# A change to a kernel

A Trainium2 kernel in Tile. Each change is traced through the code before it is run; then its result is given, and at the end why.

## The inputs

From the reference program:

~~~python
D_MODEL = 1024
BATCH = 1
SEQ = 1024
DEPTH = 1
CHUNK = 64
PLE_DIM = 256
HG_HEADS = 4
HG_DK = 128
HG_DV = (D_MODEL // 2) // HG_HEADS
HG_WIDTH = HG_HEADS * HG_DV
ML_HEADS = 4
ML_DV = (D_MODEL // 2) // ML_HEADS
ML_DQK = ML_DV // 2
ML_WIDTH = ML_HEADS * ML_DV
MIX_WIDTH = HG_WIDTH + ML_WIDTH
CONV_K = 4
D_FF = ((8 * D_MODEL + 3 * 256 - 1) // (3 * 256)) * 256
ALPHA = float((2 * DEPTH) ** 0.25)
BETA = float((8 * DEPTH) ** -0.25)
LN_EPS = 1e-5
RMS_EPS = 1e-6
ML_I_BIAS = -2.0
ML_F_BIAS_LO = 3.0
ML_F_BIAS_HI = 6.0
PROJ_SIZES = (
    HG_HEADS * HG_DK,
    HG_HEADS * HG_DK,
    HG_WIDTH,
    HG_WIDTH,
    ML_HEADS * ML_DQK,
    ML_HEADS * ML_DQK,
    ML_WIDTH,
    ML_WIDTH,
    ML_HEADS,
    ML_HEADS,
)
PROJ_WIDTH = sum(PROJ_SIZES)
kernel_name = "hymba_hgrn2_mlstm_deepnorm_block"
_first_inputs = setup_inputs
_narrow_inputs = setup_inputs
~~~

The reference program's inputs, by name, type and shape:

~~~text
x: float32 [1, 1024, 1024]
p: float32 [1, 1, 1024, 256]
w_in: float32 [1, 1024, 3592]
b_in: float32 [1, 3592]
hg_lb_logits: float32 [2, 512]
ml_conv_w: float32 [1, 4, 512]
ml_conv_b: float32 [1, 512]
hg_norm_g: float32 [1, 512]
ml_norm_g: float32 [1, 512]
w_out: float32 [1, 1024, 1024]
ln1_g: float32 [1, 1024]
ln1_b: float32 [1, 1024]
w_ffn_gate: float32 [1, 1024, 2816]
w_ffn_up: float32 [1, 1024, 2816]
w_ffn_down: float32 [1, 2816, 1024]
ln2_g: float32 [1, 1024]
ln2_b: float32 [1, 1024]
ple_w_proj: float32 [1, 256, 1024]
ple_w_gate: float32 [1, 1024, 1024]
ple_b_gate: float32 [1, 1024]
~~~

## The kernel

This version passes the check below.

~~~python
from contextlib import ExitStack
import numpy as np
import concourse.bass as bass
import concourse.tile as tile
from concourse import mybir
from concourse._compat import with_exitstack
F32 = mybir.dt.float32
F32R = mybir.dt.float32r
U8 = mybir.dt.uint8
AF = mybir.ActivationFunctionType
OP = mybir.AluOpType
AX = mybir.AxisListType
PSUM = bass.MemoryType.PSUM
DRAM = bass.MemoryType.DRAM
P = 128
S = 1024
D = 1024
NC = 8
KT = 8
DFF = 2816
NF = DFF // P
HB = 512
LEVELS = (1, 2, 4, 8, 16, 32, 64)
ALPHA = 2.0 ** 0.25
LN_EPS = 1e-5
RMS_EPS = 1e-6
NEG = -1e30
class Ctx:
    pass
@with_exitstack
def block_kernel(ctx, tc, a, out):
    g = Ctx()
    g.tc, g.nc, g.a, g.out = tc, tc.nc, a, out
    nc = tc.nc
    g.act, g.dve, g.pool, g.pe, g.sp = nc.scalar, nc.vector, nc.gpsimd, nc.tensor, nc.sync
    consts = ctx.enter_context(tc.tile_pool(name="consts", bufs=1))
    dram = ctx.enter_context(tc.tile_pool(name="dram", bufs=1, space=DRAM))
    xt = ctx.enter_context(tc.tile_pool(name="xt", bufs=4))
    mp = ctx.enter_context(tc.tile_pool(name="mp", bufs=16))
    g.hv_d = dram.tile([NC, P, 512], F32, name="hv_d")
    g.mv_d = dram.tile([NC, P, 512], F32, name="mv_d")
    g.mq_d = dram.tile([NC, P, 4, P], F32, name="mq_d")
    g.x1_d = dram.tile([NC, P, D], F32, name="x1_d")
    g.pp_d = dram.tile([NC, P, D], F32, name="pp_d")
    g.h_d = dram.tile([NF, P, S], F32, name="h_d")
    def const(name, p_=consts):
        t = p_.tile(list(a[name].shape), F32, name="c_" + name, bufs=1)
        g.sp.dma_start(t, a[name])
        return t
    def big(name):
        return xt.tile([P, KT, HB], F32R, tag="big", bufs=4, name=name)
    def mtile(name):
        return mp.tile([P, HB], F32, tag="m", bufs=16, name=name)
    def split(hi, lo, raw):
        g.act.copy(hi, raw)
        g.dve.tensor_sub(lo, raw, hi.bitcast(F32))
    def mm3(acc, lhs, rhs, first, last):
        (lh, ll), (rh, rl) = lhs, rhs
        g.pe.matmul(acc, lh, rh, start=first, stop=False)
        g.pe.matmul(acc, lh, rl, start=False, stop=False)
        g.pe.matmul(acc, ll, rh, start=False, stop=last)
    def weights(pool_, width, nraw, nhl):
        def wtile(src, n=1024):
            raw = pool_.tile([P, width], F32, name="wraw", bufs=nraw)
            g.sp.dma_start(raw[:, :n], src)
            hi = pool_.tile([P, width], F32R, name="whi", bufs=nhl)
            lo = pool_.tile([P, width], F32R, name="wlo", bufs=nhl)
            split(hi[:, :n], lo[:, :n], raw[:, :n])
            return hi, lo
        return wtile
    def bcast(nm, p_, n=D):
        t = p_.tile([P, n], F32, name="b_" + nm, bufs=1)
        g.sp.dma_start(t, bass.AP(tensor=a[nm].tensor, offset=a[nm].offset, ap=[[0, P], [1, n]]))
        return t
    g.const, g.big, g.mtile, g.split, g.mm3, g.weights, g.bcast = const, big, mtile, split, mm3, weights, bcast
    g.ident = const("ident")
    g.ln1c = const("ln1c")
    g.m8 = consts.tile([P, 8], F32)
    g.dve.memset(g.m8, -0.5)
    def ln_rows(y, p_):
        st = p_.tile([P, 2, 6], F32, name="st6")
        for s in range(2):
            g.dve.bn_stats(st[:, s], y[:, s * HB:(s + 1) * HB])
        mv = p_.tile([P, 2], F32, name="mvs")
        g.dve.bn_aggr(mv, st)
        ve = p_.tile([P, 1], F32, name="ve")
        g.dve.tensor_scalar(ve, mv[:, 1:2], LN_EPS, None, op0=OP.add)
        rs = p_.tile([P, 1], F32, name="rsd")
        g.pool.tensor_tensor(rs, ve, g.m8[:, :1], op=OP.pow)
        g.dve.tensor_scalar(y, y, mv[:, 0:1], rs, op0=OP.subtract, op1=OP.mult)
    g.ln_rows = ln_rows
    g.mix = {}
    with tc.tile_pool(name="wp", bufs=3) as wp:
        g.wp = wp
        g.wtile = weights(wp, 1056, 2, 3)
        with ExitStack() as es:
            mixers(g, es)
        with ExitStack() as es:
            out_proj(g, es)
    with ExitStack() as es:
        ffn_up(g, es)
    with ExitStack() as es:
        ffn_down(g, es)
def mixers(g, es):
    a, act, dve, pool, pe, sp = g.a, g.act, g.dve, g.pool, g.pe, g.sp
    wtile, mm3, split, mtile = g.wtile, g.mm3, g.split, g.mtile
    ident = g.ident
    kc = es.enter_context(g.tc.tile_pool(name="kc", bufs=1))
    mx = es.enter_context(g.tc.tile_pool(name="mx", bufs=2))
    ps = es.enter_context(g.tc.tile_pool(name="psA", bufs=1, space=PSUM))
    def bank(tag, shape, name):
        return ps.tile(shape, F32, tag=tag, bufs={"ft": 2, "hg": 3, "ml": 3}[tag], name=name)
    xh, xl = [], []
    for b in range(2):
        xh.append(g.big("xh"))
        xl.append(g.big("xl"))
    def load_x(k):
        for b in range(2):
            raw = mtile("xraw")
            act.dma_start(raw, a["xT"][:, k, b * HB:(b + 1) * HB])
            split(xh[b][:, k], xl[b][:, k], raw)
    mvg = [wtile(a["wt0"][:, kk], 1056) for kk in range(2)]
    gts = kc.tile([P, NC, 8], F32)
    accs = [bank(("ft", "ft", "hg", "hg", "hg", "ml", "ml", "ml")[t], [P, 512], f"tok{t}") for t in range(NC)]
    def xs(t, k):
        tt = slice((t % 4) * P, (t % 4 + 1) * P)
        return xh[t // 4][:, k, tt], xl[t // 4][:, k, tt]
    def ws(hl, k, n):
        return tuple(w[:, (k % 4) * n:(k % 4 + 1) * n] for w in hl[k // 4])
    for k in range(KT):
        load_x(k)
        for t in range(NC):
            mm3(accs[t][:, :264], xs(t, k), ws(mvg, k, 264), k == 0, k == KT - 1)
    btok = g.bcast("btok", kc, 1032)
    fbias = g.const("fbias", kc)
    lbl = g.const("lbl", kc)
    convw = g.const("convw", kc)
    convb = g.const("convb", kc)
    normg = g.const("normg", kc)
    causal = g.const("causal", kc)
    eye4 = g.const("eye4", kc)
    def stage(nm):
        return mx.tile([P, HB], F32, name="st", bufs=2)
    def put_tok(c, acc, off, n, dst):
        vs = stage("vs")
        dve.tensor_add(vs[:, :n], acc[:, :n], btok[:, off:off + n])
        if n == 264:
            dve.tensor_copy(gts[:, c], vs[:, 256:264])
        act.dma_start(dst, vs[:, 0:256])
    for t in range(NC):
        put_tok(t, accs[t], 0, 264, g.mv_d[t, :, 0:256])
    def tok_group(nm, off, dst, d0):
        hl = [wtile(a[nm][:, kk], 1024) for kk in range(2)]
        for t in range(NC):
            acc = bank("ft", [P, 512], "ft")
            for k in range(KT):
                mm3(acc[:, :256], xs(t, k), ws(hl, k, 256), k == 0, k == KT - 1)
            put_tok(t, acc, off, 256, dst[t, :, d0:d0 + 256])
    def f_tile(i, evac):
        hi, lo = (t[:, :1024].rearrange("p (k f) -> p k f", k=KT) for t in wtile(a["wf"][i]))
        for b in range(2):
            acc = bank("ft", [P, 512], "ft")
            for k in range(KT):
                mm3(acc, (hi[:, k], lo[:, k]), (xh[b][:, k], xl[b][:, k]), k == 0, k == KT - 1)
            evac(b, acc)
    tok_group("wt1", 264, g.mv_d, 256)
    sm = {}
    for nm in ("ab", "en", "u1", "cr", "lf", "ig"):
        sm[nm] = kc.tile([P, NC, 4], F32, name="gp_" + nm)
    z = gts[:, :, 4:8]
    ab, en, u1, cr = sm["ab"], sm["en"], sm["u1"], sm["cr"]
    dve.scalar_tensor_tensor(ab, z, -1.0, z, op0=OP.mult, op1=OP.max)
    act.activation(en, ab, AF.Exp, scale=-1.0)
    dve.tensor_scalar(u1, en, 1.0, None, op0=OP.add)
    act.activation(ab, u1, AF.Ln)
    dve.scalar_tensor_tensor(cr, u1, -1.0, en, op0=OP.add, op1=OP.subtract)
    dve.reciprocal(u1, u1)
    dve.tensor_mul(cr, cr, u1)
    dve.tensor_sub(ab, ab, cr)
    dve.scalar_tensor_tensor(sm["lf"], z, 0.0, ab, op0=OP.min, op1=OP.subtract)
    dve.tensor_copy(sm["ig"], gts[:, :, 0:4])
    nfb = kc.tile([P, 4], F32)
    dve.tensor_scalar(nfb, fbias[:, 0:4], -1.0, None, op0=OP.mult)
    lb = kc.tile([P, 4], F32)
    omlb = kc.tile([P, 4], F32)
    le = kc.tile([P, 4, 2], F32)
    lm = kc.tile([P, 4], F32)
    dve.tensor_max(lm, lbl[:, :, 0], lbl[:, :, 1])
    for r in range(2):
        dve.tensor_sub(le[:, :, r], lbl[:, :, r], lm)
    act.activation(le, le, AF.Exp)
    dve.tensor_add(lm, le[:, :, 0], le[:, :, 1])
    dve.reciprocal(lm, lm)
    dve.tensor_mul(lb, le[:, :, 0], lm)
    dve.tensor_mul(omlb, le[:, :, 1], lm)
    for j in range(4):
        up = mx.tile([P, 3 + S], F32, name="upad", bufs=1)
        dve.memset(up[:, 0:3], 0.0)
        def conv_evac(b, acc):
            act.activation(up[:, 3 + b * HB:3 + (b + 1) * HB], acc, AF.Identity,
                           bias=fbias[:, 8 + j:9 + j], scale=1.0)
            r = stage("st")
            s0 = b * HB
            dve.tensor_scalar(r, up[:, s0:s0 + HB], convw[:, j, 0:1], convb[:, j:j + 1], op0=OP.mult, op1=OP.add)
            for k in range(1, 4):
                dve.scalar_tensor_tensor(r, up[:, s0 + k:s0 + k + HB], convw[:, j, k:k + 1], r,
                                         op0=OP.mult, op1=OP.add)
            act.activation(r, r, AF.Silu)
            act.dma_start(g.mq_d[4 * b:4 * b + 4, :, j].rearrange("c p t -> p c t"),
                          r.rearrange("p (c t) -> p c t", c=4))
        f_tile(8 + j, conv_evac)
    def staged(nm, n=512):
        t = g.wp.tile([P, 1056], F32, name="wraw", bufs=2)
        sp.dma_start(t[:, :n], a[nm].rearrange("p h t -> p (h t)"))
        return t[:, :n].rearrange("p (h t) -> p h t", t=P)
    sel = kc.tile([P, 2, P], F32R)
    selr = staged("sel")
    dve.tensor_copy(sel, selr[:, 0:2])
    lhsD = [kc.tile([P, P], F32R, name=f"lhsD{i}") for i in range(2)]
    wrow = [kc.tile([P, P], F32R, name=f"wrow{i}") for i in range(2)]
    for i in range(2):
        dve.tensor_copy(lhsD[i], selr[:, 2])
        dve.tensor_copy(wrow[i], selr[:, 3])
    ind = staged("ind")
    rhsD = [kc.tile([P, 4, P], F32R, name="rhsD0")] * 2
    dve.tensor_copy(rhsD[0], ind)
    rcol = [kc.tile([64, P], F32, name=f"rcol{i}") for i in range(2)]
    for i in range(2):
        dve.memset(rcol[i], 0.0)
    lvl = kc.tile([P, 7, 256], U8)
    for l0, l1 in ((0, 4), (4, 7)):
        n = (l1 - l0) * 256
        raw = g.wp.tile([P, 1056], F32, name="wraw", bufs=2)
        rv = raw[:, :n].rearrange("p (l t) -> p l t", t=256)
        sp.dma_start(rv, a["lvl"][:, l0:l1])
        dve.tensor_copy(lvl[:, l0:l1], rv)
    ones_row = kc.tile([4, P], F32)
    dve.memset(ones_row, 1.0)
    Cst = kc.tile([P, 2, 129], F32)
    dve.memset(Cst, 0.0)
    mst = [kc.tile([4, 1], F32, name=f"mst{i}") for i in range(2)]
    dve.memset(mst[0], 0.0)
    mixT = g.mix
    for k in (4, 5, 6, 7, 0, 1, 2, 3):
        for b in range(2):
            mixT[k, b] = mtile(f"mix{k}")
    def rms(tag, views, scale_r):
        sq = mx.tile([P, 4, P], F32, name="sq", bufs=1)
        for sl, v in views:
            act.activation(sq[:, sl], v, AF.Square)
        ss = mx.tile([P, 4], F32, name="ss" + tag)
        dve.tensor_reduce(ss, sq, axis=AX.X, op=OP.add)
        if scale_r is not None:
            dve.tensor_mul(ss, ss, scale_r)
            dve.tensor_mul(ss, ss, scale_r)
        dve.tensor_scalar(ss, ss, 1.0 / P, RMS_EPS, op0=OP.mult, op1=OP.add)
        rs = mx.tile([P, 4], F32, name="rs" + tag)
        pool.tensor_tensor(rs, ss, g.m8[:, :4], op=OP.pow)
        if scale_r is not None:
            dve.tensor_mul(rs, rs, scale_r)
        on = mx.tile([P, 4, P], F32, name="on" + tag, bufs=1)
        for sl, v in views:
            n = len(range(4)[sl])
            dve.tensor_mul(on[:, sl], v, rs[:, sl][:, :, None].to_broadcast([P, n, P]))
        return on
    def mlstm(c):
        i = c % 2
        qk = mx.tile([P, 4, P], F32, name="mqk")
        sp.dma_start(qk, g.mq_d[c])
        v = mx.tile([P, 4, 129], F32, name="mv")
        sp.dma_start(v[:, :, 0:P], g.mv_d[c].rearrange("p (h d) -> p h d", h=4))
        dve.memset(v[:, :, P:P + 1], 1.0)
        pg = bank("ml", [P, 2, P], "pg")
        pe.transpose(pg[0:4, 0], sm["ig"][:, c], ident)
        pe.transpose(pg[0:4, 1], sm["lf"][:, c], ident)
        mprev, mnew = mst[i], mst[1 - i]
        def row(nm, dt=F32, bufs=1):
            return mx.tile([4, P], dt, name=nm, bufs=bufs)
        gg = row("g")
        dve.tensor_tensor_scan(gg, ones_row, pg[0:4, 1], 0.0, op0=OP.mult, op1=OP.add)
        ar = row("ar")
        dve.tensor_sub(ar, pg[0:4, 0], gg)
        M = row("M")
        dve.tensor_tensor_scan(M, ar, ar, mprev, op0=OP.max, op1=OP.max)
        dve.tensor_add(mnew, gg[:, P - 1:P], M[:, P - 1:P])
        nme = mx.tile([4, 1], F32, name="nme")
        dve.tensor_scalar(nme, M[:, P - 1:P], -1.0, None, op0=OP.mult)
        mt = row("mt")
        dve.tensor_add(mt, gg, M)
        act.activation(rcol[i][32:36], mt, AF.Exp, scale=-1.0)
        act.activation(rcol[i][0:4], ar, AF.Exp, bias=nme, scale=1.0)
        wi = row("wi")
        act.activation(wi, M, AF.Exp, bias=mprev, scale=-1.0)
        mh = row("mh", F32R)
        dve.tensor_scalar(mh, M, -1.0, None, op0=OP.mult)
        ml = row("ml")
        dve.scalar_tensor_tensor(ml, M, -1.0, mh.bitcast(F32), op0=OP.mult, op1=OP.subtract)
        eb = eye4[0:4, :, None].to_broadcast([4, 4, P])
        dve.tensor_mul(rhsD[i][0:4], mh.bitcast(F32)[:, None, :].to_broadcast([4, 4, P]), eb)
        dve.tensor_mul(rhsD[i][32:36], ml[:, None, :].to_broadcast([4, 4, P]), eb)
        ah = row("ah", F32R)
        dve.tensor_copy(ah, ar)
        dve.tensor_copy(lhsD[i][64:68], ah.bitcast(F32))
        dve.tensor_sub(lhsD[i][96:100], ar, ah.bitcast(F32))
        wh = row("wh", F32R)
        dve.tensor_copy(wh, wi)
        dve.tensor_copy(wrow[i][0:4], wh.bitcast(F32))
        dve.tensor_sub(wrow[i][32:36], wi, wh.bitcast(F32))
        pc = bank("ml", [P, 64], "pc")
        pe.transpose(pc, rcol[i], ident[0:64, 0:64])
        cols = mx.tile([P, 64], F32, name="cols")
        act.copy(cols, pc)
        pw = bank("ml", [P, 2, P], "pw")
        for p in range(2):
            pe.matmul(pw[:, p], sel[:, p], wrow[i], start=True, stop=True)
        qw = mx.tile([P, 2, P], F32, name="qw", bufs=1)
        dve.scalar_tensor_tensor(qw, qk[:, 0:2], 0.125, pw, op0=OP.mult, op1=OP.mult)
        wold = mx.tile([P, 2], F32, name="wold")
        dve.tensor_copy(wold, pw[:, :, P - 1])
        pd = bank("ml", [P, 4, P], "pd")
        pe.matmul(pd, lhsD[i], rhsD[i], start=True, stop=True)
        E = mx.tile([P, 4, P], F32, name="E")
        dve.tensor_tensor(E, pd, causal[:, None, :].to_broadcast([P, 4, P]), op=OP.min)
        act.activation(E, E, AF.Exp)
        for q in range(2):
            pr = slice(64 * q, 64 * q + 64)
            pq = bank("ml", [P, 2, P], "pq")
            for p in range(2):
                pe.matmul(pq[:, p], qk[pr, 2 + p], qk[pr, p], start=True, stop=True)
            Eq = E[:, q::2]
            dve.scalar_tensor_tensor(Eq, pq, 0.125, Eq, op0=OP.mult, op1=OP.mult)
        pk = bank("ml", [P, 2, P], "pk")
        for p in range(2):
            pe.transpose(pk[:, p], qk[:, 2 + p], ident)
        kws = mx.tile([P, 4, 64], F32, name="kws", bufs=1)
        dve.tensor_mul(kws, pk.rearrange("p a (b d) -> p (a b) d", b=2),
                       cols[:, 0:4, None].to_broadcast([P, 4, 64]))
        views = []
        den = mx.tile([P, 4], F32, name="den")
        for q in range(2):
            pr = slice(64 * q, 64 * q + 64)
            pn = bank("ml", [P, 2, 129], "pn")
            for p in range(2):
                pe.matmul(pn[:, p], E[:, 2 * p + q], v[:, 2 * p + q], start=True, stop=c == 0)
                if c:
                    pe.matmul(pn[:, p], qw[pr, p], Cst[pr, p], start=False, stop=True)
            dn = den[:, q::2]
            dve.tensor_max(dn, pn[:, :, P], cols[:, 32 + q:36:2])
            dve.scalar_tensor_tensor(dn, pn[:, :, P], -1.0, dn, op0=OP.mult, op1=OP.max)
            views.append((slice(q, 4, 2), pn[:, :, 0:P]))
        dve.reciprocal(den, den)
        if c < NC - 1:
            pst = bank("ml", [P, 2, 129], "pst")
            for h in range(4):
                pe.matmul(pst[64 * (h % 2):64 * (h % 2) + 64, h // 2], kws[:, h], v[:, h], start=True, stop=True)
            for p in range(2):
                dve.scalar_tensor_tensor(Cst[:, p], Cst[:, p], wold[:, p:p + 1], pst[:, p], op0=OP.mult, op1=OP.add)
        on = rms("m", views, den)
        pt = bank("ml", [P, 4, P], "pt")
        for h in range(4):
            pe.transpose(pt[:, h], on[:, h], ident)
        tt = slice((c % 4) * P, (c % 4 + 1) * P)
        for h in range(4):
            act.copy(mixT[4 + h, c // 4][:, tt], pt[:, h])
    for c in range(NC):
        mlstm(c)
    def hf_tile(h):
        r = []
        def evac(b, acc):
            f = mx.tile([P, HB], F32, name="f")
            k = mx.tile([P, HB], F32, name="k")
            act.activation(f, acc, AF.Sigmoid, bias=fbias[:, h:h + 1], scale=1.0)
            act.activation(k, acc, AF.Sigmoid, bias=nfb[:, h:h + 1], scale=-1.0)
            dve.tensor_scalar(f, f, omlb[:, h:h + 1], lb[:, h:h + 1], op0=OP.mult, op1=OP.add)
            dve.tensor_scalar(k, k, omlb[:, h:h + 1], None, op0=OP.mult)
            r.append((f, k))
        f_tile(h, evac)
        return r
    def hq_tile(h):
        r = []
        def evac(b, acc):
            q = mx.tile([P, HB], F32, name="q")
            act.activation(q, acc, AF.Silu, bias=fbias[:, 4 + h:5 + h], scale=1.0)
            r.append(q)
        f_tile(4 + h, evac)
        return r
    state = {}
    def hgrn(h, b, q, k, f):
        v = mx.tile([P, 4, P], F32, name="hv")
        sp.dma_start(v, g.hv_d[4 * b:4 * b + 4, :, h * P:(h + 1) * P].rearrange("c p d -> p c d"))
        q, k, f = (t.rearrange("p (c t) -> p c t", c=4) for t in (q, k, f))
        A = mx.tile([P, 4, P], F32, name="A")
        pd = bank("hg", [P, 4, P], "sc")
        for c in range(4):
            pe.matmul(pd[:, c], k[:, c], q[:, c], start=True, stop=True)
        dve.tensor_mul(A, pd, ident[:, None, :].to_broadcast([P, 4, P]))
        dve.tensor_mul(q, q, f)
        tot = f.rearrange("p c t -> p (c t)")
        for li, L in enumerate(LEVELS):
            pd = bank("hg", [P, 4, P], "sc")
            n = 2 * L
            if L == 64:
                for c in range(4):
                    pe.matmul(pd[0:64, c, 0:64], k[:, c, 0:64], q[:, c, 64:128], start=True, stop=True)
                act.copy(A[0:64, :, 64:128], pd[0:64, :, 0:64])
            else:
                for c in range(4):
                    pe.matmul(pd[:, c], k[:, c], q[:, c], start=True, stop=True)
                vw = lambda t: t.rearrange("p h (b n) -> p (h b) n", n=n)[:, :, L:n]
                dve.copy_predicated(vw(A), lvl[:, li].rearrange("p (b l) -> p b l", l=L), vw(pd))
            nb = 256 // L
            tv = tot.rearrange("p (b two) -> p b two", two=2)
            qv = q.rearrange("p h (b n) -> p (h b) n", n=n)[:, :, L:n]
            kv = k.rearrange("p h (b n) -> p (h b) n", n=n)[:, :, 0:L]
            dve.tensor_mul(qv, qv, tv[:, :, 0:1].to_broadcast([P, nb, L]))
            dve.tensor_mul(kv, kv, tv[:, :, 1:2].to_broadcast([P, nb, L]))
            nt = mx.tile([P, nb], F32, name=f"tot{L}", bufs=1 if L < 64 else 2)
            dve.tensor_mul(nt, tv[:, :, 0], tv[:, :, 1])
            tot = nt
        pk = bank("hg", [P, 4, P], "pkt")
        for c in range(4):
            pe.transpose(pk[:, c], k[:, c], ident)
        kt = mx.tile([P, 4, P], F32, name="kt", bufs=1)
        act.copy(kt, pk)
        pst = bank("hg", [P, 4, P], "hst")
        for c in range(4):
            pe.matmul(pst[:, c], kt[:, c], v[:, c], start=True, stop=True)
        Sn = mx.tile([P, 4, P], F32, name="Sn", bufs=2)
        for c in range(4):
            prev = Sn[:, c - 1] if c else state.get(h)
            if prev is None:
                dve.tensor_copy(Sn[:, c], pst[:, c])
            else:
                dve.scalar_tensor_tensor(Sn[:, c], prev, tot[:, c:c + 1], pst[:, c], op0=OP.mult, op1=OP.add)
        po = bank("hg", [P, 4, P], "po")
        for c in range(4):
            prev = Sn[:, c - 1] if c else state.get(h)
            pe.matmul(po[:, c], A[:, c], v[:, c], start=True, stop=prev is None)
            if prev is not None:
                pe.matmul(po[:, c], q[:, c], prev, start=False, stop=True)
        state[h] = Sn[:, 3]
        on = rms("h", [(slice(0, 4), po)], None)
        pt = bank("hg", [P, 4, P], "pt")
        for c in range(4):
            pe.transpose(pt[:, c], on[:, c], ident)
        act.copy(mixT[h, b], pt.rearrange("p c t -> p (c t)"))
    def head(h):
        fk = hf_tile(h)
        qs = hq_tile(h)
        for b in range(2):
            hgrn(h, b, qs[b], fk[b][1], fk[b][0])
    for hp in range(2):
        tok_group(f"wt{2 + hp}", 520 + 256 * hp, g.hv_d, 256 * hp)
        head(2 * hp)
        head(2 * hp + 1)
    for j in (4, 5, 6, 7, 0, 1, 2, 3):
        def gate_evac(b, acc):
            r = stage("st")
            act.activation(r, acc, AF.Silu if j < 4 else AF.Sigmoid, bias=fbias[:, 12 + j:13 + j], scale=1.0)
            m = mixT[j, b]
            dve.scalar_tensor_tensor(m, m, normg[:, j:j + 1], r, op0=OP.mult, op1=OP.mult)
        f_tile(12 + j, gate_evac)
KORD = (4, 5, 6, 7, 0, 1, 2, 3)
def out_proj(g, es):
    a, act, dve, pool, pe, sp = g.a, g.act, g.dve, g.pool, g.pe, g.sp
    wtile, mm3, split = g.wtile, g.mm3, g.split
    lnp = es.enter_context(g.tc.tile_pool(name="lnp", bufs=2))
    ps = es.enter_context(g.tc.tile_pool(name="psB", bufs=1, space=PSUM))
    ln1g, ln1b = g.bcast("ln1g", lnp), g.bcast("ln1b", lnp)
    g.x1T = {}
    def acc_bank(name):
        return ps.tile([P, 512], F32, tag="wo", bufs=6, name=name)
    def w_out(b):
        mh, ml = g.big("mixh"), g.big("mixl")
        for k in KORD:
            split(mh[:, k], ml[:, k], g.mix[k, b])
        ys = [lnp.tile([P, D], F32, name="y", bufs=5) for _ in range(4)]
        for t in range(4):
            act.dma_start(ys[t], a["x"][(4 * b + t) * P:(4 * b + t + 1) * P])
        for s in range(2):
            accs = [acc_bank(f"wo{t}") for t in range(4)]
            for i, k in enumerate(KORD):
                if i % 2 == 0:
                    hi, lo = wtile(a["wo"][s, k // 2])
                ks = slice((k % 2) * HB, (k % 2 + 1) * HB)
                for t in range(4):
                    tt = slice(t * P, (t + 1) * P)
                    mm3(accs[t], (mh[:, k, tt], ml[:, k, tt]), (hi[:, ks], lo[:, ks]), i == 0, i == KT - 1)
            for t in range(4):
                hs = slice(s * HB, (s + 1) * HB)
                dve.scalar_tensor_tensor(ys[t][:, hs], ys[t][:, hs], ALPHA, accs[t], op0=OP.mult, op1=OP.add)
        for t in range(4):
            g.ln_rows(ys[t], lnp)
        for k in range(KT):
            pt = ps.tile([P, 4, P], F32, tag="pt", bufs=2, name="pt")
            for t in range(4):
                pe.transpose(pt[:, t], ys[t][:, k * P:(k + 1) * P], g.ident)
            g.x1T[k, b] = g.mtile(f"x1T{k}")
            act.activation(g.x1T[k, b], pt.rearrange("p c t -> p (c t)"), AF.Identity,
                           bias=g.ln1c[:, 1, k:k + 1], scale=g.ln1c[:, 0, k:k + 1])
        for t in range(4):
            dve.tensor_mul(ys[t], ys[t], ln1g)
            dve.tensor_add(ys[t], ys[t], ln1b)
            act.dma_start(g.x1_d[4 * b + t], ys[t])
    for b in range(2):
        w_out(b)
    wpp = [wtile(a["wpp"][s]) for s in range(2)]
    for b in range(2):
        ph, pl = (t[:, :1024].rearrange("p (k t) -> p k t", k=2) for t in wtile(a["pT"][b]))
        for t in range(4):
            tt = slice(t * P, (t + 1) * P)
            for s in range(2):
                pp = acc_bank("pp")
                for k in range(2):
                    ks = slice(k * HB, (k + 1) * HB)
                    mm3(pp, (ph[:, k, tt], pl[:, k, tt]), tuple(w[:, ks] for w in wpp[s]), k == 0, k == 1)
                r = lnp.tile([P, HB], F32, name="ppo")
                act.copy(r, pp)
                act.dma_start(g.pp_d[4 * b + t, :, s * HB:(s + 1) * HB], r)
def ffn_up(g, es):
    a, act, dve, pool, pe, sp = g.a, g.act, g.dve, g.pool, g.pe, g.sp
    cb = es.enter_context(g.tc.tile_pool(name="cb", bufs=3))
    fw = es.enter_context(g.tc.tile_pool(name="fw", bufs=4))
    ps = es.enter_context(g.tc.tile_pool(name="psC", bufs=2, space=PSUM))
    x = g.x1T
    def summed(name):
        return fw.tile([P, HB], F32, tag="ws", bufs=3, name=name)
    def combo(t, terms):
        for k in range(4):
            (k0, b0), op = terms[0], None
            raw = x[k0 + k, b0]
            if len(terms) > 1:
                (k1, b1), op = terms[1]
                raw = summed("xs")
                dve.tensor_tensor(raw, x[k0 + k, b0], x[k1 + k, b1], op=op)
            g.split(t[:, k], t[:, 4 + k], raw)
        return t
    def cbt(name):
        return cb.tile([P, KT, HB], F32R, tag="cb", bufs=3, name=name)
    ADD, SUB = OP.add, OP.subtract
    XA = combo(g.big("XA"), [(0, 0)])
    XB = combo(g.big("XB"), [(0, 0), ((4, 0), ADD)])
    XC = combo(g.big("XC"), [(4, 1)])
    XD = combo(g.big("XD"), [(0, 1), ((4, 1), ADD)])
    XE = combo(cbt("XE"), [(0, 0), ((4, 1), ADD)])
    XF = combo(cbt("XF"), [(0, 1), ((0, 0), SUB)])
    XG = combo(cbt("XG"), [(4, 0), ((4, 1), SUB)])
    def product(name, wa, wb, op, xc):
        raw = wa
        if wb is not None:
            raw = summed("wsum")
            dve.tensor_tensor(raw, wa, wb, op=op)
        hi = fw.tile([P, 4, P], F32R, name="fhi", bufs=8)
        lo = fw.tile([P, 4, P], F32R, name="flo", bufs=8)
        g.split(hi.rearrange("p k f -> p (k f)"), lo.rearrange("p k f -> p (k f)"), raw)
        acc = ps.tile([P, HB], F32, tag="q", bufs=8, name=name)
        for k in range(4):
            g.mm3(acc, (hi[:, k], lo[:, k]), (xc[:, k], xc[:, 4 + k]), k == 0, k == 3)
        return acc
    def keep(acc, name):
        t = fw.tile([P, HB], F32, tag="S", bufs=3, name=name)
        act.copy(t, acc)
        return t
    for f in range(NF):
        G = fw.tile([P, 1024], F32, name="wG", bufs=2)
        sp.dma_start(G, a["wg"][f])
        U = fw.tile([P, 1024], F32, name="wU", bufs=2)
        sp.dma_start(U, a["wu"][f])
        g0, g1, u0, u1 = G[:, 0:HB], G[:, HB:], U[:, 0:HB], U[:, HB:]
        s3 = keep(product("m3", u0, u1, SUB, XA), "s3")
        m5 = product("m5", u1, None, None, XB)
        c12 = g.mtile("c12")
        dve.tensor_add(c12, m5, s3)
        s2 = keep(product("m2", g0, None, None, XD), "s2")
        d = g.mtile("d")
        pool.tensor_sub(d, s3, s2)
        m4 = product("m4", g1, g0, SUB, XC)
        c21 = g.mtile("c21")
        dve.tensor_add(c21, m4, s2)
        sil1 = g.mtile("sil1")
        act.activation(sil1, c21, AF.Silu)
        s1 = keep(product("m1", g0, u1, ADD, XE), "s1")
        pool.tensor_add(d, d, s1)
        w = g.mtile("w")
        pool.tensor_sub(w, c21, c12)
        dve.tensor_add(w, w, d)
        m6 = product("m6", g0, u0, ADD, XF)
        h1 = g.mtile("h1")
        dve.tensor_add(h1, m6, d)
        dve.tensor_mul(h1, h1, sil1)
        act.dma_start(g.h_d[f, :, HB:], h1)
        m7 = product("m7", g1, u1, ADD, XG)
        sil0 = g.mtile("sil0")
        dve.tensor_add(sil0, m7, w)
        act.activation(sil0, sil0, AF.Silu)
        dve.tensor_mul(sil0, sil0, c12)
        act.dma_start(g.h_d[f, :, 0:HB], sil0)
def ffn_down(g, es):
    a, act, dve, pool, pe, sp = g.a, g.act, g.dve, g.pool, g.pe, g.sp
    mm3, split = g.mm3, g.split
    wd = es.enter_context(g.tc.tile_pool(name="wd", bufs=3))
    fp = es.enter_context(g.tc.tile_pool(name="fp", bufs=2))
    ps = es.enter_context(g.tc.tile_pool(name="psD", bufs=1, space=PSUM))
    wtile = g.weights(wd, 1024, 3, 3)
    ln2g, ln2b, pleb = (g.bcast(n, fp) for n in ("ln2g", "ln2b", "pleb"))
    def acc_bank(name):
        return ps.tile([P, 512], F32, tag="dn", bufs=6, name=name)
    def down(b):
        ys = [fp.tile([P, D], F32, name="y", bufs=8) for _ in range(4)]
        for t in range(4):
            act.dma_start(ys[t], g.x1_d[4 * b + t])
        for s in range(2):
            accs = [acc_bank(f"dn{t}") for t in range(4)]
            for f in range(NF):
                if f % 2 == 0:
                    hi, lo = wtile(a["wd"][s, f // 2])
                ks = slice((f % 2) * HB, (f % 2 + 1) * HB)
                hr = g.mtile("hr")
                sp.dma_start(hr, g.h_d[f, :, b * HB:(b + 1) * HB])
                hh = fp.tile([P, HB], F32R, name="hh", bufs=3)
                hl = fp.tile([P, HB], F32R, name="hl", bufs=3)
                split(hh, hl, hr)
                for t in range(4):
                    tt = slice(t * P, (t + 1) * P)
                    mm3(accs[t], (hh[:, tt], hl[:, tt]), (hi[:, ks], lo[:, ks]), f == 0, f == NF - 1)
            for t in range(4):
                ss = slice(s * HB, (s + 1) * HB)
                dve.scalar_tensor_tensor(ys[t][:, ss], ys[t][:, ss], ALPHA, accs[t], op0=OP.mult, op1=OP.add)
        x2h, x2l = g.big("x2h"), g.big("x2l")
        for t in range(4):
            tt = slice(t * P, (t + 1) * P)
            g.ln_rows(ys[t], fp)
            dve.tensor_mul(ys[t], ys[t], ln2g)
            dve.tensor_add(ys[t], ys[t], ln2b)
            for j in range(2):
                pt = ps.tile([P, 4, P], F32, tag="pt", bufs=2, name="pt")
                for q in range(4):
                    pe.transpose(pt[:, q], ys[t][:, (4 * j + q) * P:(4 * j + q + 1) * P], g.ident)
                js = slice(4 * j, 4 * j + 4)
                split(x2h[:, js, tt], x2l[:, js, tt], pt)
        return ys, x2h, x2l
    def ple(b, ys, x2h, x2l):
        for s in range(2):
            ss = slice(s * HB, (s + 1) * HB)
            w4 = None
            accs = [acc_bank(f"pg{t}") for t in range(4)]
            for k in range(KT):
                if k % 2 == 0:
                    hi, lo = wtile(a["wpg"][s, k // 2])
                ks = slice((k % 2) * HB, (k % 2 + 1) * HB)
                for t in range(4):
                    tt = slice(t * P, (t + 1) * P)
                    mm3(accs[t], (x2h[:, k, tt], x2l[:, k, tt]), (hi[:, ks], lo[:, ks]), k == 0, k == KT - 1)
            for t in range(4):
                pp = g.mtile("pp")
                sp.dma_start(pp, g.pp_d[4 * b + t, :, ss])
                zg = fp.tile([P, HB], F32, name="zg")
                dve.tensor_add(zg, accs[t], pleb[:, ss])
                act.activation(zg, zg, AF.Sigmoid)
                dve.tensor_mul(zg, zg, pp)
                o = fp.tile([P, HB], F32, name="o")
                dve.tensor_add(o, zg, ys[t][:, ss])
                act.dma_start(g.out[(4 * b + t) * P:(4 * b + t + 1) * P, ss], o)
    parts = [down(b) for b in range(2)]
    for b in range(2):
        ple(b, *parts[b])
def _layout(inputs):
    i = {k: np.asarray(v) for k, v in inputs.items()}
    c = np.ascontiguousarray
    w = i["w_in"][0]
    bi = i["b_in"][0]
    HQ, HF, HV, HG, MQ, MK, MV, MO, GT = 0, 512, 1024, 1536, 2048, 2304, 2560, 3072, 3584
    cols = [HF + 128 * h for h in range(4)] + [HQ + 128 * h for h in range(4)]
    cols += [MQ, MQ + 128, MK, MK + 128]
    cols += [HG + 128 * h for h in range(4)] + [MO + 128 * h for h in range(4)]
    def ftile(m, c0):
        return m[:, c0:c0 + P].reshape(-1, P, P).transpose(1, 0, 2).reshape(P, -1)
    def tokw(m):
        n = m.shape[1]
        return c(m.reshape(2, 4, P, n).transpose(2, 0, 1, 3).reshape(P, 2, 4 * n))
    def halves(m):
        kk = m.shape[0] // 256
        return c(m.reshape(kk, 2, P, 2, HB).transpose(3, 0, 2, 1, 4).reshape(2, kk, P, 2 * HB))
    toks = [np.concatenate([w[:, MV:MV + 256], w[:, GT:GT + 8]], 1)]
    toks += [w[:, o:o + 256] for o in (MV + 256, HV, HV + 256)]
    r = {}
    r["x"] = i["x"][0]
    r["xT"] = c(i["x"][0].T.reshape(KT, P, S).transpose(1, 0, 2))
    r["pT"] = c(i["p"][0, 0].T.reshape(2, P, 2, HB).transpose(2, 1, 0, 3).reshape(2, P, 2 * HB))
    r["wf"] = c(np.stack([ftile(w, k) for k in cols]))
    for n, t in enumerate(toks):
        r[f"wt{n}"] = tokw(t)
    r["btok"] = c(np.concatenate([bi[MV:MV + 256], bi[GT:GT + 8], bi[MV + 256:MV + 512], bi[HV:HV + 512]]))
    r["fbias"] = c(np.stack([bi[k:k + P] for k in cols], 1))
    r["lbl"] = c(i["hg_lb_logits"].reshape(2, 4, P).transpose(2, 1, 0))
    r["convw"] = c(i["ml_conv_w"][0].reshape(4, 4, P).transpose(2, 1, 0))
    r["convb"] = c(i["ml_conv_b"][0].reshape(4, P).T)
    r["normg"] = c(np.concatenate([i["hg_norm_g"][0].reshape(4, P), i["ml_norm_g"][0].reshape(4, P)]).T)
    r["ln1c"] = c(np.stack([i["ln1_g"][0].reshape(KT, P).T, i["ln1_b"][0].reshape(KT, P).T], 1))
    r["wo"] = halves(i["w_out"][0])
    r["wg"] = c(np.stack([ftile(i["w_ffn_gate"][0], f * P) for f in range(NF)]))
    r["wu"] = c(np.stack([ftile(i["w_ffn_up"][0], f * P) for f in range(NF)]))
    r["wd"] = halves(i["w_ffn_down"][0])
    r["wpp"] = halves(i["ple_w_proj"][0])[:, 0]
    r["wpg"] = halves(i["ple_w_gate"][0])
    for nm, k in (("ln1g", "ln1_g"), ("ln1b", "ln1_b"), ("ln2g", "ln2_g"), ("ln2b", "ln2_b"), ("pleb", "ple_b_gate")):
        r[nm] = c(i[k][0])
    return r
def _shape_constants():
    r = {}
    r["ident"] = np.eye(P, dtype=np.float32)
    s = np.arange(P)
    lvl = np.zeros((P, 7, 4, 64), np.float32)
    for li, L in enumerate(LEVELS):
        tsec = s[(s // L) % 2 == 1]
        m = (s[:, None] // (2 * L) == tsec[None] // (2 * L)) & ((s[:, None] // L) % 2 == 0)
        lvl[:, li] = m[:, None, :]
    r["lvl"] = lvl.reshape(P, 7, 256)
    r["causal"] = np.where(s[:, None] <= s[None], 0.0, NEG).astype(np.float32)
    eye4 = np.zeros((P, 4), np.float32)
    eye4[:4] = np.eye(4)
    r["eye4"] = eye4
    sel = np.zeros((P, 4, P), np.float32)
    for p in range(2):
        for q in range(2):
            for base in (0, 32):
                sel[base + 2 * p + q, p, 64 * q:64 * q + 64] = 1.0
    sel[0:4, 2] = 1.0
    sel[32:36, 2] = 1.0
    r["sel"] = sel
    ind = np.zeros((P, 4, P), np.float32)
    for h in range(4):
        ind[64 + h, h] = 1.0
        ind[96 + h, h] = 1.0
    r["ind"] = ind
    return r
def kernel(**inputs):
    import concourse.bacc as bacc
    from concourse.bass_utils import run_bass_kernel_spmd as run
    nc = bacc.Bacc("TRN2", target_bir_lowering=False, num_devices=1)
    arrays = {**_layout(inputs), **_shape_constants()}
    args = {}
    feed = {}
    for name, v in arrays.items():
        v = np.ascontiguousarray(v)
        feed["in_" + name] = v
        args[name] = nc.dram_tensor("in_" + name, v.shape, mybir.dt.from_np(v.dtype), kind="ExternalInput").ap()
    out = nc.dram_tensor("out_0", (S, D), F32, kind="ExternalOutput").ap()
    with tile.TileContext(nc) as tc:
        block_kernel(tc, args, out)
    r = run(nc, [feed], core_ids=[0])
    return r.results[0]["out_0"].reshape(1, S, D)
~~~

## The check

Each version is built for the chip and then run in the instruction-level simulator with its race detector on. The run must end, and the outputs must be finite and agree with the reference within bounds. A version can fail by a data race, a semaphore race, a deadlock, NaN or inf, wrong values, a read of memory that it has not written, or a refusal by the build. The simulator fills memory that was never written with NaN and refuses most reads of bytes that still belong to an earlier tile. Tile gives a tile its slot at its first write; tiles of one tag take their slots in the order in which the code first writes them, while other ready work may be reordered; a deadlock over slots is found when the kernel is built. The race detector takes semaphore waits and drains, with what follows from them, as order. Queue order serves between TensorE's matmuls and transposes, except in the row-tile case below; on another engine it does not order a compute instruction's write after an earlier compute instruction's read, whatever the distance. It also counts as data races, when nothing orders them, two engines on one PSUM bank and 32-partition quadrant, reads included; two matmuls from different row tiles of one tiling mode into one bank and quadrant; and two Pool instructions in which different Q7 cores both read or both write the same 16 partitions, the cores being counted from each operand's start partition. A wait on an engine's compute instruction covers its earlier compute instructions. Most reads of SBUF or PSUM bytes last written under another tensor's name are refused, padding included.

## Change 1, to the kernel above

~~~diff
--- before.py
+++ after.py
@@ -90,7 +90,7 @@
         g.dve.tensor_scalar(y, y, mv[:, 0:1], rs, op0=OP.subtract, op1=OP.mult)
     g.ln_rows = ln_rows
     g.mix = {}
-    with tc.tile_pool(name="wp", bufs=3) as wp:
+    with tc.tile_pool(reuse_waits="tile", name="wp", bufs=3) as wp:
         g.wp = wp
         g.wtile = weights(wp, 1056, 2, 3)
         with ExitStack() as es:
@@ -105,11 +105,11 @@
     a, act, dve, pool, pe, sp = g.a, g.act, g.dve, g.pool, g.pe, g.sp
     wtile, mm3, split, mtile = g.wtile, g.mm3, g.split, g.mtile
     ident = g.ident
-    kc = es.enter_context(g.tc.tile_pool(name="kc", bufs=1))
-    mx = es.enter_context(g.tc.tile_pool(name="mx", bufs=2))
-    ps = es.enter_context(g.tc.tile_pool(name="psA", bufs=1, space=PSUM))
+    kc = es.enter_context(g.tc.tile_pool(reuse_waits="tile", name="kc", bufs=1))
+    mx = es.enter_context(g.tc.tile_pool(reuse_waits="tile", name="mx", bufs=2))
+    ps = es.enter_context(g.tc.tile_pool(reuse_waits="tile", name="psA", bufs=1, space=PSUM))
     def bank(tag, shape, name):
-        return ps.tile(shape, F32, tag=tag, bufs={"ft": 2, "hg": 3, "ml": 3}[tag], name=name)
+        return ps.tile(shape, F32, tag=tag, bufs={"ft": 2, "gt": 1, "hg": 3, "ml": 2}[tag], name=name)
     xh, xl = [], []
     for b in range(2):
         xh.append(g.big("xh"))
@@ -121,7 +121,7 @@
             split(xh[b][:, k], xl[b][:, k], raw)
     mvg = [wtile(a["wt0"][:, kk], 1056) for kk in range(2)]
     gts = kc.tile([P, NC, 8], F32)
-    accs = [bank(("ft", "ft", "hg", "hg", "hg", "ml", "ml", "ml")[t], [P, 512], f"tok{t}") for t in range(NC)]
+    accs = [bank(("ft", "ft", "gt", "hg", "hg", "hg", "ml", "ml")[t], [P, 512], f"tok{t}") for t in range(NC)]
     def xs(t, k):
         tt = slice((t % 4) * P, (t % 4 + 1) * P)
         return xh[t // 4][:, k, tt], xl[t // 4][:, k, tt]
@@ -131,7 +131,11 @@
         load_x(k)
         for t in range(NC):
             mm3(accs[t][:, :264], xs(t, k), ws(mvg, k, 264), k == 0, k == KT - 1)
-    btok = g.bcast("btok", kc, 1032)
+    btok = kc.tile([P, 520], F32)
+    def load_btok(off, n):
+        src = a["btok"]
+        sp.dma_start(btok[:, :n], bass.AP(tensor=src.tensor, offset=src.offset + off, ap=[[0, P], [1, n]]))
+    load_btok(0, 520)
     fbias = g.const("fbias", kc)
     lbl = g.const("lbl", kc)
     convw = g.const("convw", kc)
@@ -156,10 +160,10 @@
             for k in range(KT):
                 mm3(acc[:, :256], xs(t, k), ws(hl, k, 256), k == 0, k == KT - 1)
             put_tok(t, acc, off, 256, dst[t, :, d0:d0 + 256])
-    def f_tile(i, evac):
+    def f_tile(i, evac, tag="ft"):
         hi, lo = (t[:, :1024].rearrange("p (k f) -> p k f", k=KT) for t in wtile(a["wf"][i]))
         for b in range(2):
-            acc = bank("ft", [P, 512], "ft")
+            acc = bank(tag, [P, 512], tag)
             for k in range(KT):
                 mm3(acc, (hi[:, k], lo[:, k]), (xh[b][:, k], xl[b][:, k]), k == 0, k == KT - 1)
             evac(b, acc)
@@ -193,17 +197,18 @@
     dve.reciprocal(lm, lm)
     dve.tensor_mul(lb, le[:, :, 0], lm)
     dve.tensor_mul(omlb, le[:, :, 1], lm)
+    up = kc.tile([P, 3 + HB], F32, name="upad")
     for j in range(4):
-        up = mx.tile([P, 3 + S], F32, name="upad", bufs=1)
-        dve.memset(up[:, 0:3], 0.0)
         def conv_evac(b, acc):
-            act.activation(up[:, 3 + b * HB:3 + (b + 1) * HB], acc, AF.Identity,
-                           bias=fbias[:, 8 + j:9 + j], scale=1.0)
+            if b == 0:
+                dve.memset(up[:, 0:3], 0.0)
+            else:
+                dve.tensor_copy(up[:, 0:3], up[:, HB:HB + 3])
+            act.activation(up[:, 3:3 + HB], acc, AF.Identity, bias=fbias[:, 8 + j:9 + j], scale=1.0)
             r = stage("st")
-            s0 = b * HB
-            dve.tensor_scalar(r, up[:, s0:s0 + HB], convw[:, j, 0:1], convb[:, j:j + 1], op0=OP.mult, op1=OP.add)
+            dve.tensor_scalar(r, up[:, 0:HB], convw[:, j, 0:1], convb[:, j:j + 1], op0=OP.mult, op1=OP.add)
             for k in range(1, 4):
-                dve.scalar_tensor_tensor(r, up[:, s0 + k:s0 + k + HB], convw[:, j, k:k + 1], r,
+                dve.scalar_tensor_tensor(r, up[:, k:k + HB], convw[:, j, k:k + 1], r,
                                          op0=OP.mult, op1=OP.add)
             act.activation(r, r, AF.Silu)
             act.dma_start(g.mq_d[4 * b:4 * b + 4, :, j].rearrange("c p t -> p c t"),
@@ -368,7 +373,7 @@
         r = []
         def evac(b, acc):
             f = mx.tile([P, HB], F32, name="f")
-            k = mx.tile([P, HB], F32, name="k")
+            k = mx.tile([P, HB], F32, name="k", bufs=3)
             act.activation(f, acc, AF.Sigmoid, bias=fbias[:, h:h + 1], scale=1.0)
             act.activation(k, acc, AF.Sigmoid, bias=nfb[:, h:h + 1], scale=-1.0)
             dve.tensor_scalar(f, f, omlb[:, h:h + 1], lb[:, h:h + 1], op0=OP.mult, op1=OP.add)
@@ -379,7 +384,7 @@
     def hq_tile(h):
         r = []
         def evac(b, acc):
-            q = mx.tile([P, HB], F32, name="q")
+            q = mx.tile([P, HB], F32, name="q", bufs=3)
             act.activation(q, acc, AF.Silu, bias=fbias[:, 4 + h:5 + h], scale=1.0)
             r.append(q)
         f_tile(4 + h, evac)
@@ -449,8 +454,9 @@
         qs = hq_tile(h)
         for b in range(2):
             hgrn(h, b, qs[b], fk[b][1], fk[b][0])
+    load_btok(520, 512)
     for hp in range(2):
-        tok_group(f"wt{2 + hp}", 520 + 256 * hp, g.hv_d, 256 * hp)
+        tok_group(f"wt{2 + hp}", 256 * hp, g.hv_d, 256 * hp)
         head(2 * hp)
         head(2 * hp + 1)
     for j in (4, 5, 6, 7, 0, 1, 2, 3):
@@ -459,14 +465,26 @@
             act.activation(r, acc, AF.Silu if j < 4 else AF.Sigmoid, bias=fbias[:, 12 + j:13 + j], scale=1.0)
             m = mixT[j, b]
             dve.scalar_tensor_tensor(m, m, normg[:, j:j + 1], r, op0=OP.mult, op1=OP.mult)
-        f_tile(12 + j, gate_evac)
+        f_tile(12 + j, gate_evac, "gt")
+    wpp = [wtile(a["wpp"][s]) for s in range(2)]
+    for b in range(2):
+        ph, pl = (t[:, :1024].rearrange("p (k t) -> p k t", k=2) for t in wtile(a["pT"][b]))
+        for t in range(4):
+            tt = slice(t * P, (t + 1) * P)
+            for s in range(2):
+                pp = bank("gt", [P, 512], "pp")
+                for k in range(2):
+                    ks = slice(k * HB, (k + 1) * HB)
+                    mm3(pp, (ph[:, k, tt], pl[:, k, tt]), tuple(w[:, ks] for w in wpp[s]), k == 0, k == 1)
+                r = stage("ppo")
+                act.copy(r, pp)
+                act.dma_start(g.pp_d[4 * b + t, :, s * HB:(s + 1) * HB], r)
 KORD = (4, 5, 6, 7, 0, 1, 2, 3)
 def out_proj(g, es):
     a, act, dve, pool, pe, sp = g.a, g.act, g.dve, g.pool, g.pe, g.sp
     wtile, mm3, split = g.wtile, g.mm3, g.split
-    lnp = es.enter_context(g.tc.tile_pool(name="lnp", bufs=2))
-    ps = es.enter_context(g.tc.tile_pool(name="psB", bufs=1, space=PSUM))
-    ln1g, ln1b = g.bcast("ln1g", lnp), g.bcast("ln1b", lnp)
+    lnp = es.enter_context(g.tc.tile_pool(reuse_waits="tile", name="lnp", bufs=2))
+    ps = es.enter_context(g.tc.tile_pool(reuse_waits="tile", name="psB", bufs=1, space=PSUM))
     g.x1T = {}
     def acc_bank(name):
         return ps.tile([P, 512], F32, tag="wo", bufs=6, name=name)
@@ -474,7 +492,7 @@
         mh, ml = g.big("mixh"), g.big("mixl")
         for k in KORD:
             split(mh[:, k], ml[:, k], g.mix[k, b])
-        ys = [lnp.tile([P, D], F32, name="y", bufs=5) for _ in range(4)]
+        ys = [lnp.tile([P, D], F32, name="y", bufs=4) for _ in range(4)]
         for t in range(4):
             act.dma_start(ys[t], a["x"][(4 * b + t) * P:(4 * b + t + 1) * P])
         for s in range(2):
@@ -499,52 +517,39 @@
             act.activation(g.x1T[k, b], pt.rearrange("p c t -> p (c t)"), AF.Identity,
                            bias=g.ln1c[:, 1, k:k + 1], scale=g.ln1c[:, 0, k:k + 1])
         for t in range(4):
-            dve.tensor_mul(ys[t], ys[t], ln1g)
-            dve.tensor_add(ys[t], ys[t], ln1b)
             act.dma_start(g.x1_d[4 * b + t], ys[t])
-    for b in range(2):
-        w_out(b)
-    wpp = [wtile(a["wpp"][s]) for s in range(2)]
-    for b in range(2):
-        ph, pl = (t[:, :1024].rearrange("p (k t) -> p k t", k=2) for t in wtile(a["pT"][b]))
-        for t in range(4):
-            tt = slice(t * P, (t + 1) * P)
-            for s in range(2):
-                pp = acc_bank("pp")
-                for k in range(2):
-                    ks = slice(k * HB, (k + 1) * HB)
-                    mm3(pp, (ph[:, k, tt], pl[:, k, tt]), tuple(w[:, ks] for w in wpp[s]), k == 0, k == 1)
-                r = lnp.tile([P, HB], F32, name="ppo")
-                act.copy(r, pp)
-                act.dma_start(g.pp_d[4 * b + t, :, s * HB:(s + 1) * HB], r)
+    w_out(0)
+    g.XA = x_combo(g, g.big("XA"), [(0, 0)], dve)
+    g.XB = x_combo(g, g.big("XB"), [(0, 0), ((4, 0), OP.add)], dve)
+    w_out(1)
+def x_combo(g, t, terms, eng):
+    for k in range(4):
+        k0, b0 = terms[0]
+        raw = g.x1T[k0 + k, b0]
+        if len(terms) > 1:
+            (k1, b1), op = terms[1]
+            raw = g.mtile("xs")
+            eng.tensor_tensor(raw, g.x1T[k0 + k, b0], g.x1T[k1 + k, b1], op=op)
+        g.split(t[:, k], t[:, 4 + k], raw)
+    return t
 def ffn_up(g, es):
     a, act, dve, pool, pe, sp = g.a, g.act, g.dve, g.pool, g.pe, g.sp
-    cb = es.enter_context(g.tc.tile_pool(name="cb", bufs=3))
-    fw = es.enter_context(g.tc.tile_pool(name="fw", bufs=4))
-    ps = es.enter_context(g.tc.tile_pool(name="psC", bufs=2, space=PSUM))
-    x = g.x1T
+    cb = es.enter_context(g.tc.tile_pool(reuse_waits="tile", name="cb", bufs=3))
+    fs = es.enter_context(g.tc.tile_pool(reuse_waits="tile", name="fs", bufs=3))
+    fw = es.enter_context(g.tc.tile_pool(reuse_waits="tile", name="fw", bufs=4))
+    ps = es.enter_context(g.tc.tile_pool(reuse_waits="tile", name="psC", bufs=2, space=PSUM))
     def summed(name):
         return fw.tile([P, HB], F32, tag="ws", bufs=3, name=name)
-    def combo(t, terms):
-        for k in range(4):
-            (k0, b0), op = terms[0], None
-            raw = x[k0 + k, b0]
-            if len(terms) > 1:
-                (k1, b1), op = terms[1]
-                raw = summed("xs")
-                dve.tensor_tensor(raw, x[k0 + k, b0], x[k1 + k, b1], op=op)
-            g.split(t[:, k], t[:, 4 + k], raw)
-        return t
+    combo = lambda t, terms, eng: x_combo(g, t, terms, eng)
     def cbt(name):
         return cb.tile([P, KT, HB], F32R, tag="cb", bufs=3, name=name)
     ADD, SUB = OP.add, OP.subtract
-    XA = combo(g.big("XA"), [(0, 0)])
-    XB = combo(g.big("XB"), [(0, 0), ((4, 0), ADD)])
-    XC = combo(g.big("XC"), [(4, 1)])
-    XD = combo(g.big("XD"), [(0, 1), ((4, 1), ADD)])
-    XE = combo(cbt("XE"), [(0, 0), ((4, 1), ADD)])
-    XF = combo(cbt("XF"), [(0, 1), ((0, 0), SUB)])
-    XG = combo(cbt("XG"), [(4, 0), ((4, 1), SUB)])
+    XA, XB = g.XA, g.XB
+    XD = combo(g.big("XD"), [(0, 1), ((4, 1), ADD)], dve)
+    XC = combo(g.big("XC"), [(4, 1)], dve)
+    XE = combo(cbt("XE"), [(0, 0), ((4, 1), ADD)], pool)
+    XF = combo(cbt("XF"), [(0, 1), ((0, 0), SUB)], dve)
+    XG = combo(cbt("XG"), [(4, 0), ((4, 1), SUB)], pool)
     def product(name, wa, wb, op, xc):
         raw = wa
         if wb is not None:
@@ -558,7 +563,7 @@
             g.mm3(acc, (hi[:, k], lo[:, k]), (xc[:, k], xc[:, 4 + k]), k == 0, k == 3)
         return acc
     def keep(acc, name):
-        t = fw.tile([P, HB], F32, tag="S", bufs=3, name=name)
+        t = fs.tile([P, HB], F32, tag="S", bufs=3, name=name)
         act.copy(t, acc)
         return t
     for f in range(NF):
@@ -598,17 +603,22 @@
 def ffn_down(g, es):
     a, act, dve, pool, pe, sp = g.a, g.act, g.dve, g.pool, g.pe, g.sp
     mm3, split = g.mm3, g.split
-    wd = es.enter_context(g.tc.tile_pool(name="wd", bufs=3))
-    fp = es.enter_context(g.tc.tile_pool(name="fp", bufs=2))
-    ps = es.enter_context(g.tc.tile_pool(name="psD", bufs=1, space=PSUM))
+    wd = es.enter_context(g.tc.tile_pool(reuse_waits="tile", name="wd", bufs=3))
+    fp = es.enter_context(g.tc.tile_pool(reuse_waits="tile", name="fp", bufs=2))
+    ps = es.enter_context(g.tc.tile_pool(reuse_waits="tile", name="psD", bufs=1, space=PSUM))
     wtile = g.weights(wd, 1024, 3, 3)
     ln2g, ln2b, pleb = (g.bcast(n, fp) for n in ("ln2g", "ln2b", "pleb"))
+    ln1g, ln1b = (g.bcast(n, fp) for n in ("ln1g", "ln1b"))
+    for r in (ln1g, ln1b):
+        dve.tensor_scalar(r, r, ALPHA, None, op0=OP.mult)
     def acc_bank(name):
         return ps.tile([P, 512], F32, tag="dn", bufs=6, name=name)
     def down(b):
         ys = [fp.tile([P, D], F32, name="y", bufs=8) for _ in range(4)]
         for t in range(4):
             act.dma_start(ys[t], g.x1_d[4 * b + t])
+            dve.tensor_mul(ys[t], ys[t], ln1g)
+            dve.tensor_add(ys[t], ys[t], ln1b)
         for s in range(2):
             accs = [acc_bank(f"dn{t}") for t in range(4)]
             for f in range(NF):
@@ -625,7 +635,7 @@
                     mm3(accs[t], (hh[:, tt], hl[:, tt]), (hi[:, ks], lo[:, ks]), f == 0, f == NF - 1)
             for t in range(4):
                 ss = slice(s * HB, (s + 1) * HB)
-                dve.scalar_tensor_tensor(ys[t][:, ss], ys[t][:, ss], ALPHA, accs[t], op0=OP.mult, op1=OP.add)
+                dve.tensor_add(ys[t][:, ss], ys[t][:, ss], accs[t])
         x2h, x2l = g.big("x2h"), g.big("x2l")
         for t in range(4):
             tt = slice(t * P, (t + 1) * P)
~~~

### Trace

1. The hunks in order.
- Most pools gain `reuse_waits="tile"`; `consts`, `dram`, `xt` and `mp` do not.
- `psA`: banks become `ft` 2, `gt` 1, `hg` 3, `ml` 2, and `accs` is retagged.
- `btok` shrinks to 520 columns and is loaded twice.
- `f_tile` gains a tag.
- `upad` moves to `kc` at 515 columns, with a carried head of 3.
- `k` and `q` get `bufs=3`.
- The last two token groups use offsets 0 and 256. Gate tiles use `gt`.
- The `wpp`/`pT` block moves into `mixers`, on `gt` and `st`.
- `out_proj`: `y` drops to 4 bufs, `ln1g`/`ln1b` leave, and XA and XB are built between `w_out(0)` and `w_out(1)` by `x_combo`, whose sums use `g.mtile("xs")`.
- `ffn_up`: XD, XC, XE, XF and XG go through `x_combo`, two on Pool; `S` moves to pool `fs`.
- `ffn_down`: `ln1g`/`ln1b` are scaled by ALPHA and applied on load; the residual becomes `tensor_add`.

2. `reuse_waits`. Its implementation is not printed. Nothing below rests on it.

3. PSUM `psA`: 2+1+3+2 = 8 banks, and eight `accs` take 2 `ft`, 1 `gt`, 3 `hg`, 2 `ml`. Do two `ml` banks suffice in `mlstm`? The order is pg, pc, pw, pd, pq, pq, pk, pn, pn, pst, pt. Up to the second pn, each tile needs one of the tiles holding the two `ml` slots released, and those readers (`gg`, `ar`, `cols`, `qw`, `wold`, `E`, `Eq`, `kws`) need nothing later. Those readers need only pn and `den`, and `dve.reciprocal(den, den)` does not need pst. Other ready work may pass the blocked pst, so the squares and the `on` products run, pn is freed, then pst and pt follow. No cycle arises here.

4. `btok`: the array is 256+8+256+512 columns. The first load covers 0..519; `wt0` reads 0..263, `wt1` reads 264..519. The second load puts 520..1031 in columns 0..511, and `256 * hp` reads 0..255 and 256..511. The reload follows the earlier reads in code on the same tile, which Tile tracks. Values match.

5. `upad`: at b=0, columns 0..2 are zero and 3..514 hold tokens 0..511. At b=1, `dve.tensor_copy(up[:, 0:3], up[:, HB:HB + 3])` takes columns 512..514, tokens 509..511, before the activation overwrites them. The ranges are disjoint. Tap k reads `up[:, k:k + HB]`, at most column 514. At the next j the memset restarts the head. This equals the old indexing.

6. Space in `mixers`, bytes per partition, rounded to 32: `xt` 65536, `mp` 32768, `consts` 608, `wp` 8×4224 = 33792, together 132704. `kc`: old 15680, minus 2048 (`btok`), plus 2080 (`upad`) = 15712. `mx`: old 63040, minus 4128 (`upad`), plus 4096 (`k`, `q`) = 63008. The total is 211424 against about 208 KiB, the usable figure in the Trainium skill's SBUF page. It fits, unchanged from before.

7. Space in `ffn_down`: `xt`+`mp`+`consts` 98912; `wd` 36864; `fp` five broadcasts 20480, `y` 32768, `hh`/`hl` 12288, `zg`/`o` 8192, small tiles 320. The sum is 209824, which fits. `ffn_up`: 98912 + `cb` 49152 + `fs` 6144 + `ws` 6144 + `fhi`/`flo` 32768 + `wG`/`wU` 16384 = 209504, which fits.

8. Moved `wpp` block: `pp` uses `gt`, 1 bank; each is evacuated by `act.copy(r, pp)` before the next is needed. `wpp` holds two `whi`/`wlo` pairs and each `pT` tile uses the third; the second `pT` waits for the first one's matmuls, which precede it. `pp_d` is read only in `ple`. It closes.

9. LN1 affine: the stored row is normalised only; on reload it becomes `ys*(ALPHA*g) + ALPHA*b`, and `tensor_add` adds the accumulator. That equals ALPHA·x1 + acc. `x1T` still takes its own affine from `ln1c`. Values match.

10. The `m` tag across `out_proj`. `mp` has 16 slots. At entry they hold `mix[k, b]`, 8×2 = 16. In `w_out(0)` the splits read `mix[k,0]` and free 8 slots. `g.x1T[k, b] = g.mtile(f"x1T{k}")` then takes all 8 for b=0. Occupied: 8 `mix[·,1]` + 8 `x1T[·,0]` = 16, free 0.

11. XA has one term, so no sum tile: it only reads `x1T[0..3,0]` and fills `big`. XB has two terms: `raw = g.mtile("xs")`, followed by `eng.tensor_tensor(raw, ...)`, a first write that needs a seventeenth slot. Can one come free?
- `x1T[0..3,0]` are read later by XB, XE and XF; `x1T[4..7,0]` by XB and XG. None is releasable.
- After `mixers`, `mix[·,1]` is read only by `split(mh[:, k], ml[:, k], g.mix[k, b])` in `w_out(1)`.

12. Could that split run ahead as ready work? It first writes `mixh` for b=1, a tile of tag `big`. The first-write order in that tag is mixh0, mixl0, XA, XB, mixh1, mixl1. Tiles of one tag are first written in code order, so mixh1 waits for XB's first write. XB's first write is `split(t[:, 0], ...)` of `xs`, which waits for an `m` slot, which waits for `mix[·,1]`'s release, which waits for mixh1. The ring closes with no exit: XB ← xs ← slot ← mix[k,1] read ← mixh1 ← XB. The four `big` slots do not matter to it.

13. Was the old code free of this? Its XB sum used `summed("xs")`, tag `ws` of `fw` with 3 slots, and XB came after `w_out(1)`. Both protections are gone.

14. `ffn_up`, taken alone: 16 `x1T` tiles are live when XD asks for `mtile("xs")`. `x1T[0..3]` are needed until XF and `x1T[4..7]` until XG for both b, and XF and XG need `xs` tiles later in the same tag. This is a second ring, independent of the first.

15. Pool sums for XE and XG: F32 tiles in SBUF, no PSUM operand, so legal under the Trainium skill's GPSIMD page. Moving `S` to `fs` keeps 3 slots and the same lifetimes.

16. Weighing: indexing, values, space and PSUM all hold. The slot ring at XB holds on every schedule, is met first, and is backed by a second at XD. The forecast is a deadlock over slots of tag `m` against tag `big`, found when the kernel is built, before any value is computed.

Verdict before the run: it deadlocks (chance of passing: 4 in 100).

### Result

The version deadlocked.

~~~text
DeadlockException: Deadlock detected!
Tile wG_5917 (needed by I-5918, InstDMACopy from kernel.py::571) is waiting for a slot of tag 'wG' (without tag= or offset=, a tile's tag is its name) of pool 'fw' (bufs=2); all of that tag's slots are held by wG_5597, wG_5757.
Tile wU_5919 (needed by I-5920, InstDMACopy from kernel.py::573) is waiting for a slot of tag 'wU' (without tag= or offset=, a tile's tag is its name) of pool 'fw' (bufs=2); all of that tag's slots are held by wU_5599, wU_5759.
Tile fhi_5622 (needed by I-5624, InstTensorCopy from kernel.py::55) is waiting for a slot of tag 'fhi' (without tag= or offset=, a tile's tag is its name) of pool 'fw' (bufs=8); all of that tag's slots are held by fhi_5443, fhi_5462, fhi_5481, fhi_5504, fhi_5527, fhi_5552, fhi_5575, fhi_5603.
Tile wsum_5733 (needed by I-5734, InstTensorTensor from kernel.py::557) is waiting for a slot of tag 'ws' of pool 'fw' (bufs=3); all of that tag's slots are held by wsum_5662, wsum_5685, wsum_5710.
Tile whi_5085 (needed by I-5087, InstTensorCopy from kernel.py::55) is waiting for a slot of tag 'whi' (without tag= or offset=, a tile's tag is its name) of pool 'wp' (bufs=3); all of that tag's slots are held by whi_4995, whi_5025, whi_5055.
Tile wraw_5151 (needed by I-5152, InstDMACopy from kernel.py::65) is waiting for a slot of tag 'wraw' (without tag= or offset=, a tile's tag is its name) of pool 'wp' (bufs=2); all of that tag's slots are held by wraw_5083, wraw_5121.
Tile xs_4947 (needed by I-4948, InstTensorTensor from kernel.py::532) is waiting for a slot of tag 'm' of pool 'mp' (bufs=16); all of that tag's slots are held by mix0_1025, mix1_1027, mix2_1029, mix3_1031, mix4_1017, mix5_1019, mix6_1021, mix7_1023, x1T0_4882, x1T1_4889, x1T2_4896, x1T3_4903, x1T4_4910, x1T5_4917, x1T6_4924, x1T7_4931.
If the tiles on a line above must be live at the same time, raise bufs= for their tag or give some of them another tag.
  line 759, in kernel: with tile.TileContext(nc) as tc:
~~~

## Trying a fix

Steps 10 to 12 found this ring: `xs_4947` waits for tag `m` of `mp`, whose 16 slots hold `mix0_1025` to `mix7_1023` and `x1T0_4882` to `x1T7_4931`. Step 14 names its twin in `ffn_up`. Both sums need slots outside `m`; x1T and mix legitimately fill it.

~~~diff
--- before.py
+++ after.py
@@ -519,9 +519,11 @@
         for t in range(4):
             act.dma_start(g.x1_d[4 * b + t], ys[t])
+    def summed(name):
+        return lnp.tile([P, HB], F32, tag="xs", bufs=2, name=name)
     w_out(0)
-    g.XA = x_combo(g, g.big("XA"), [(0, 0)], dve)
-    g.XB = x_combo(g, g.big("XB"), [(0, 0), ((4, 0), OP.add)], dve)
+    g.XA = x_combo(g, g.big("XA"), [(0, 0)], dve, summed)
+    g.XB = x_combo(g, g.big("XB"), [(0, 0), ((4, 0), OP.add)], dve, summed)
     w_out(1)
-def x_combo(g, t, terms, eng):
+def x_combo(g, t, terms, eng, summed):
     for k in range(4):
         k0, b0 = terms[0]
@@ -529,5 +531,5 @@
         if len(terms) > 1:
             (k1, b1), op = terms[1]
-            raw = g.mtile("xs")
+            raw = summed("xs")
             eng.tensor_tensor(raw, g.x1T[k0 + k, b0], g.x1T[k1 + k, b1], op=op)
         g.split(t[:, k], t[:, 4 + k], raw)
@@ -541,5 +543,5 @@
     def summed(name):
         return fw.tile([P, HB], F32, tag="ws", bufs=3, name=name)
-    combo = lambda t, terms, eng: x_combo(g, t, terms, eng)
+    combo = lambda t, terms, eng: x_combo(g, t, terms, eng, summed)
     def cbt(name):
         return cb.tile([P, KT, HB], F32R, tag="cb", bufs=3, name=name)
~~~

XB's sums use two slots of `lnp`, freed by their splits, so XB can be written, `mixh` follows and `mix[k, 1]` is released. In `ffn_up` they use the three `ws` slots, already counted in 209504 bytes. `lnp` grows by 4096 to 20800, and `out_proj` totals 153504 bytes. No new ring appears in `big` or `ws`. The main risk is a fault hidden behind the build, such as a race or the unprinted meaning of `reuse_waits`; success is the likelier outcome. Chance of passing: 86 in 100.

The patched version passed the check.

The run confirms that the patched version builds and passes the check; it was not run on a chip. The patch cures the fault: sums no longer compete with `mix` and `x1T` for `m`. It keeps XA and XB between `w_out(0)` and `w_out(1)` and gives up 4096 bytes per partition in `lnp`. The `combo` hunk mends `ffn_up` too, but no run tested it alone; the second ring rests on the code.

## Why change 1 failed

The deciding rule is the check's: tiles of one tag are first written in code order. The split of `mix[k, 1]` could be ready work, but its output `mixh` comes after XB in tag `big`, so it cannot pass XB to free an `m` slot. Before the change the sums drew on `ws`, and XB stood after `w_out(1)`, when every `mix` tile could be released.

On a chip. The build stops while the instructions are being ordered, so no program exists and nothing reaches a chip.

The trace in hindsight. Steps 10 to 12 decided it and hold: the 8 + 8 = 16 count and the `big` order close the ring. Recounted and agreeing are 211424, 209824 and 209504 bytes, the eight PSUM banks, and the `upad` and `btok` columns. The ring in step 14 follows from the code but was not run by itself; the patched version does not have it, since `summed` serves those sums. Step 2 rests nothing on `reuse_waits`, and the ring needs nothing from it. The failing run stopped in the build and tested no values; the patched version kept the lines of steps 4, 5 and 9, and its outputs agreed with the reference within bounds.

To carry over. When a block is moved between two phases and its temporary goes to a shared tag, count that tag's live tiles at the new place. Then check whether the reader that would free one must first write a tile that comes after one of the block's own, in that tag or another.
